# A change to a kernel

A Trainium2 kernel in raw Bass. Each change is traced through the code before it is run; then its result is given, and at the end why.

## The inputs

From the reference program:

~~~python
D_MODEL = 1024
BATCH = 1
SEQ = 512
DEPTH = 4
N_MIXERS = 3
EPS = 1e-6
N_POOL_LAYERS = (DEPTH + 2) // 3
N_GDN_LAYERS = (DEPTH + 1) // 3
N_MLA_LAYERS = DEPTH // 3
POOL_WIDTH = 2 * D_MODEL
POOL_WINDOWS = (2, 4, 8, 16)
POOL_GROUP = POOL_WIDTH // len(POOL_WINDOWS)
GDN_HEADS = 8
GDN_DK = 128
GDN_DV = 256
GDN_CONV = 4
GDN_CHUNK = 64
GDN_QK = GDN_HEADS * GDN_DK
GDN_V = GDN_HEADS * GDN_DV
GDN_CONV_CH = 2 * GDN_QK + GDN_V
GDN_IN = 2 * GDN_QK + 2 * GDN_V + 2 * GDN_HEADS
MLA_HEADS = 16
MLA_NOPE = 128
MLA_ROPE = 64
MLA_V = 128
MLA_Q_LORA = 768
MLA_KV_LORA = 512
MLA_QK = MLA_NOPE + MLA_ROPE
MLA_WIDTH = MLA_HEADS * MLA_V
MLA_IN = MLA_Q_LORA + MLA_KV_LORA + MLA_ROPE + MLA_WIDTH
ROPE_THETA = 10000.0
Q_BLOCK = 128
DEPTH_2 = 2
CHUNK = 64
QBLOCK = 128
MAX_STREAM_OFFSET = 4096
D_SSD = D_MODEL
SSD_HEADDIM = 64
SSD_HEADS = D_SSD // SSD_HEADDIM
SSD_GROUPS = 4
D_STATE = 128
SSD_CONV = 4
SSD_CHUNK = CHUNK
D_CONV = D_MODEL
CONF_KERNEL = 31
DIFF_HEADS = 8
def setup_inputs(seed=0):
    out = dict(first_inputs(seed))
    for name, value in second_inputs(seed + 1).items():
        if name != "x":
            out[name + "_2"] = value
    return out
def setup_inputs(seed=0):
    import zlib
    import numpy as np
    out = dict(_drawn_inputs(seed))
    spreads = {}
    factors = {'pool_scale': 3.197,
     'gdn_norm_g': 4.18,
     'mla_q_norm_g': 8.0,
     'mla_kv_norm_g': 8.0,
     'a_conv_b_2': 2.768,
     'a_d_skip_2': 2.899,
     'a_dw_b_2': 5.383,
     'a_ln_w_2': 4.267,
     'a_ln_b_2': 8.0,
     'c_q_norm_w_2': 5.064,
     'c_k_norm_w_2': 4.475,
     'c_lq1_2': 4.045,
     'c_lk1_2': 7.879,
     'c_lk2_2': 8.0,
     'c_subln_w_2': 3.91}
    for name, (base, spread) in spreads.items():
        noise = np.random.default_rng([zlib.crc32(name.encode()), seed]).standard_normal(out[name].shape)
        drawn = base * np.exp(spread * noise) if base else spread * noise
        out[name] = __import__('jax').numpy.asarray(drawn.astype(out[name].dtype))
    for name, factor in factors.items():
        out[name] = (out[name] * factor).astype(out[name].dtype)
    return out
~~~

## The kernel

This version passes the check below. Parts that the changes do not touch are left out, as marked.

~~~python
import math
from contextlib import ExitStack
import numpy as np
SEQ, D = 512, 1024
P = 128
KD = D // P
EPS = 1e-6
RING = 4
BANKS = 4
SLOT = 1024
DMA_SCRATCH = 1024
LO_PIECE = 256
# ... lines 13 to 25 left out
class Stream:
    def __init__(self, sections):
        self.sec = {}
        slots, banks, tiles, first, next_bank = [0] * RING, [0] * BANKS, 0, 0, 0
# ... lines 30 to 60 left out
    def uses(self, sec, i, j):
        s = self.sec[sec]
        pos, before = s["slot"][j]
# ... lines 64 to 66 left out
    def bank_uses(self, sec, i, j, m):
        s = self.sec[sec]
        b, before, _ = s["tile"][j][m]
# ... lines 70 to 72 left out
        _, _, through = s["tile"][j][m]
# ... lines 74 to 78 left out
        self.at_start, self.after = [], {x: [] for x in flat}
# ... lines 80 to 94 left out
class Steps:
    def __init__(self, sem, counts):
        self.sem, self.counts, self.n = sem, counts, 0
    def turn(self):
        self.n = 0
    def done(self, name):
        self.n += 1
# ... lines 102 to 107 stand in the diff
def program(nc, T, out, counts, layers):
    from concourse import mybir
# ... lines 110 to 126 left out
    with top:
# ... lines 128 to 130 left out
        def sem(name):
            return top.enter_context(nc.semaphore(name))
        def steps(section, *engines):
            return [Steps(sem(f"{section}_{e}"), counts.setdefault((section, e), {})) for e in engines]
        xT = sb("xT", [P, KD, SEQ])
        xh = sb("xh", [P, KD, SEQ], F32R)
        xl = sb("xl", [P, KD, SEQ], F32R)
# ... lines 138 to 140 left out
        R = sb("R", [P, SEQ])
        Rt = sb("Rt", [P, SEQ])
        sq = sb("sq", [P, 2, SEQ])
        cst = sb("cst", [P, 2 * P])
        ident = cst[:, 0:P]
        ones = cst[:, P:2 * P]
        bias = sb("bias", [P, len(BIASES)])
        par = sb("par", [P, PARAMS["end"][1]])
        psum = top.enter_context(nc.psum_tensor("psum", [P, 8, SEQ], F32))
        def gbank(b):
            return psum[:, b, :]
        def wbank(b):
            return psum[:, BANKS + b, :]
        raw_landed = [sem(f"raw_landed{q}") for q in range(RING)]
        hi_ready = [sem(f"hi_ready{q}") for q in range(RING)]
        lo_ready = [sem(f"lo_ready{q}") for q in range(RING)]
        slot_used = [sem(f"slot_used{q}") for q in range(RING)]
        tile_ready = sem("tile_ready")
        bank_taken = [sem(f"bank_taken{b}") for b in range(BANKS)]
        consts_in = sem("consts_in")
        out_stored = sem("out_stored")
# ... lines 162 to 192 left out
        def slot_hi(act, sec, i, j):
# ... lines 194 to 197 left out
            act.activation(whi[:, q, 0:nk * nm * P], raw[:, q, 0:nk * nm * P], ACT.Copy).then_inc(hi_ready[q], 1)
# ... lines 199 to 210 left out
        def product(pe, sec, i, j, m, hi, lo, waits=None, k0=0, k1=None, between=None):
            q = W.pos(sec, j)
            nk, nm = W.sec[sec]["items"][j]
            b = W.bank(sec, j, m)
            k1 = nk if k1 is None else k1
            if m == k0 == 0:
                pe.wait_ge(lo_ready[q], W.uses(sec, i, j) + 2)
            if k0 == 0:
                pe.wait_ge(bank_taken[b], W.bank_uses(sec, i, j, m) + 1)
            for k in range(k0, k1):
                if waits and waits[k]:
                    pe.wait_ge(*waits[k])
                c = (k * nm + m) * P
                pe.matmul(gbank(b), whi[:, q, c:c + P], hi[:, k, :], start=k == 0, stop=False)
                pe.matmul(gbank(b), whi[:, q, c:c + P], lo[:, k, :], start=False, stop=False)
                done = pe.matmul(gbank(b), wlo[:, q, c:c + P], hi[:, k, :], start=False, stop=k == nk - 1)
                if k == nk - 1:
                    done.then_inc(*((slot_used[q], 1) if m == nm - 1 else (tile_ready, 1)))
                if between:
                    between(k)
# ... lines 231 to 235 left out
        def tile_taken(sec, i, j, m):
            return bank_taken[W.bank(sec, j, m)], W.bank_uses(sec, i, j, m) + 2
# ... lines 238 to 241 left out
        def loop(eng, n, body, first=False):
            if first:
                body(0, False)
            if n > 1:
                with eng.Fori(int(first), n - 1) as i:
                    body(i, False)
            body(n - 1, True)
        def param(name):
# ... lines 250 to 255 stand in the diff
            x_landed = [sem(f"x_landed{b}") for b in range(BLOCKS)]
            te, ve = steps("load_x", "tensor", "vector")
# ... lines 258 to 260 left out
                    sp.dma_start(xin[:, :, c], T["x"][0].rearrange("(t p) d -> p t d", p=P)[:, :, c])\
                      .then_inc(x_landed[b], 16)
# ... lines 263 to 317 stand in the diff
                    if k >= 2:
                        act.wait_ge(*te.at(f"sum {k - 2}"))
                    if k == KD:
                        act.wait_ge(*te.at(f"sum {KD - 1}"))
                        act.activation(Rt[:, :], wbank(0), ACT.Ln, bias=bias[:, 0:1], scale=1.0 / D)\
                           .then_inc(*ae.done("ln 1"))
                        act.wait_ge(*ae.at("ln 1"))
                        act.activation(R[:, :], Rt[:, :], ACT.Exp, scale=-0.5).then_inc(*ae.done("R 1"))
                    if k >= KD:
                        act.wait_ge(*ve.at(f"x {k - KD}"))
                    act.activation(sq[:, k % 2, :], xT[:, k % KD, :], ACT.Square).then_inc(*ae.done(f"square {k}"))
                act.wait_ge(*te.at(f"sum {2 * KD - 1}"))
                act.activation(Rt[:, :], wbank(0), ACT.Ln, bias=bias[:, 0:1], scale=1.0 / D)\
                   .then_inc(*ae.done("ln 2"))
                act.wait_ge(*ae.at("ln 2"))
                act.activation(Rt[:, :], Rt[:, :], ACT.Exp, scale=-0.5).then_inc(*ae.done("R 2"))
            def sum_squares(pe, k):
                pe.wait_ge(*ae.at(f"square {k}"))
                pe.matmul(wbank(0), ones, sq[:, k % 2, :], start=k % KD == 0, stop=k % KD == KD - 1)\
                  .then_inc(*te.done(f"sum {k}"))
            def first_product(pe, sec, i, j):
                product(pe, sec, i, j, 0, xh, xl, [ve.at(f"lo {k}") for k in range(KD)],
                        between=lambda k: sum_squares(pe, k))
            def vector(dve):
                dve.wait_ge(*before)
                dve.tensor_tensor(gains[:, :], gain1, gain2, ALU.mult).then_inc(*ve.done("gains"))
                dve.wait_ge(*ve.at("gains"))
                for k in range(KD):
                    dve.tensor_scalar(xh[:, k, :], xT[:, k, :], gains[:, k:k + 1], None, ALU.mult)\
                       .then_inc(*ve.done(f"hi {k}"))
                    dve.wait_ge(*ve.at(f"hi {k}"))
                    dve.scalar_tensor_tensor(out=xl[:, k, :], in0=xT[:, k, :], scalar=gains[:, k:k + 1],
                                             in1=xh[:, k, :].bitcast(F32), op0=ALU.mult, op1=ALU.subtract)\
                       .then_inc(*ve.done(f"lo {k}"))
                dve.wait_ge(*ae.at("R 1"))
                dve.wait_ge(*ve.at(f"lo {KD - 1}"))
# ... lines 354 to 356 left out
                dve.wait_ge(*ae.at("R 2"))
                dve.wait_ge(*ve.at(f"x {KD - 1}"))
                dve.tensor_tensor(R[:, :], R[:, :], Rt[:, :], ALU.mult).then_inc(*ve.done("R"))
                dve.wait_ge(*ve.at("R"))
# ... lines 361 to 363 left out
        def add_to_x(dve, sec, i, j, tiles):
            for m, t in enumerate(tiles):
                add_tile(dve, sec, i, j, m, t)
        def add_tile(dve, sec, i, j, m, t):
            dve.wait_ge(*tile_done(sec, i, j, m))
            dve.tensor_tensor(xT[:, t, :], tile(sec, j, m), xT[:, t, :], ALU.add).then_inc(*taken(sec, j, m))
        def merge(*parts):
            out = {"steps": {}}
            for e in ("sync", "gpsimd", "scalar", "vector", "tensor"):
                fs = [p[e] for p in parts if e in p]
                if fs:
                    out[e] = (lambda fs: lambda eng: [f(eng) for f in fs] and None)(fs)
                ss = [s for p in parts for s in p.get("steps", {}).get(e, [])]
                if ss:
                    out["steps"][e] = ss
            return out
        def pool_layer(n, l):
            nv = norm(n, param(f"norm_g{(0, 3)[l]}"))
# ... lines 382 to 393 left out
            scale = param(f"pool_scale{l}")
            tables_in = sem(f"pool_tables_in{n}")
            ae, ve = steps(f"pool{n}", "scalar", "vector")
            def out_at(g, m):
                return (secs[g + 1], 0, (10 if g < 3 else 0) + m // 2, m % 2)
            def tables(act):
                act.wait_ge(*x_ready_before)
# ... lines 401 to 407 left out
            def scalar(act):
                for g in range(4):
# ... lines 410 to 412 left out
                    for m in range(G):
                        act.wait_ge(*tile_taken(secs[g], 0, 4 + m, 0))
                        act.activation(gate[:, m, :], gate[:, m, :], ACT.Silu).then_inc(*ae.done(f"silu {m}"))
# ... lines 416 to 421 stand in the diff
                    for m in range(KD):
                        product(pe, *out_at(g, m), yh[:, g % 2], yl[:, g % 2],
                                [ve.at(f"y lo {k}", g) for k in range(G)])
                for g in range(4):
                    for j in range(8):
                        if g == j == 0:
                            nv["first product"](pe, secs[0], 0, 0)
# ... lines 429 to 435 left out
            def vector(dve):
# ... lines 437 to 440 left out
                def take_u(g, m):
                    dve.wait_ge(*tile_done(secs[g], 0, m, 0))
                    if g:
                        dve.wait_ge(*ve.at(f"y lo {m}", g - 1))
                    dve.tensor_tensor(u[:, m, :], tile(secs[g], m, 0), R[:, :], ALU.mult).then_inc(*taken(secs[g], m, 0))
# ... lines 446 to 449 left out
                def pooled(g, pair):
                    w = WINDOWS[g]
                    for m in pair:
                        dve.wait_ge(*tile_taken(secs[g], 0, m, 0))
                        dve.tensor_tensor_scan(cum[:, m % 2, PAD:], onesrow[:, :], u[:, m, :], 0.0,
                                               ALU.mult, ALU.add).then_inc(*ve.done(f"cum {m}"))
                    for m in pair:
                        dve.wait_ge(*ve.at(f"cum {m}", g))
                        dve.tensor_tensor(d[:, m % 2, :], cum[:, m % 2, PAD:], cum[:, m % 2, PAD - w:PAD - w + SEQ],
                                          ALU.subtract).then_inc(*ve.done(f"window {m}"))
# ... lines 460 to 463 left out
                    for m in pair:
                        dve.wait_ge(*ve.at(f"head {m}", g))
                        dve.scalar_tensor_tensor(out=u[:, m, :], in0=d[:, m % 2, :], scalar=1.0 / w, in1=u[:, m, :],
                                                 op0=ALU.mult, op1=ALU.subtract).then_inc(*ve.done(f"p {m}"))
                    for m in pair:
                        dve.wait_ge(*ve.at(f"p {m}", g))
                        dve.tensor_copy(ph[:, m, :], u[:, m, :]).then_inc(*ve.done(f"p hi {m}"))
                    for m in pair:
                        dve.wait_ge(*ve.at(f"p hi {m}", g))
                        dve.tensor_tensor(pl[:, m, :], u[:, m, :], ph[:, m, :].bitcast(F32), ALU.subtract)\
                           .then_inc(*ve.done(f"p lo {m}"))
                def gated(g, m):
# ... lines 476 to 478 left out
                    dve.scalar_tensor_tensor(out=u[:, m, :], in0=tile(at[0], at[2], at[3]),
                                             scalar=scale[:, g * G + m:g * G + m + 1], in1=gate[:, m, :],
                                             op0=ALU.mult, op1=ALU.mult).then_inc(*taken(at[0], at[2], at[3]))
                    dve.wait_ge(*tile_taken(*at))
                    dve.tensor_copy(yh[:, g % 2, m, :], u[:, m, :]).then_inc(*ve.done(f"y hi {m}"))
                    dve.wait_ge(*ve.at(f"y hi {m}", g))
                    dve.tensor_tensor(yl[:, g % 2, m, :], u[:, m, :], yh[:, g % 2, m, :].bitcast(F32), ALU.subtract)\
                       .then_inc(*ve.done(f"y lo {m}"))
# ... lines 487 to 492 stand in the diff
                        take_u(g, m)
# ... lines 494 to 499 left out
                        gated(g, m)
# ... lines 501 to 515 stand in the diff
                    for h in range(2):
                        b = (2 * t + h) % BANKS
                        if 2 * t + h >= BANKS:
                            pe.wait_ge(*ve.at(f"y {t - 2} {h}"))
                        for k in range(4):
                            last = pe.transpose(wbank(b)[:, k * P:(k + 1) * P],
                                                xT[:, 4 * h + k, t * P:(t + 1) * P], ident)
# ... lines 523 to 539 left out
        def even_layer(n, l):
            nv = two_norms(n, param("final_g"), param("a_norm_w"))
            sections = [f"ev_{s}{n}" for s in ("dt", "first", "glu", "ssd", "last", "out")]
            dt_sec, first_sec, glu_sec, sec, last_sec, out_sec = sections
# ... lines 544 to 577 left out
            dtb, alog = param("a_dt_bias"), param("a_a_log")
            conv, dw = param("a_conv"), param("a_dw")
            dskip, snw = param("a_d_skip"), param("a_ssd_norm_w")
            lnw, lnb = param("a_ln_w"), param("a_ln_b")
            mask_in = sem("even_mask_in")
            ab, tb, vbs = steps(f"ev_dt{n}", "scalar", "tensor", "vector")
            ag, vg = steps(f"ev_glu{n}", "scalar", "vector")
            ap_, vp = steps(f"ev_prep{n}", "scalar", "vector")
# ... lines 586 to 592 stand in the diff
                return ap.rearrange("p (c n) -> p c n", c=NCH)
            def at(ap, i, per, k=0, w=1):
                return ap[:, ds(i * per + k, w)] if not isinstance(i, int) else ap[:, i * per + k:i * per + k + w]
            def dt_take(dve):
                dve.wait_ge(*tile_done(dt_sec, 0, 0, 0))
                dve.tensor_tensor(tmp[0], tile(dt_sec, 0, 0), R[:, :], ALU.mult).then_inc(*taken(dt_sec, 0, 0))
                dve.memset(Q[:, :], 0.0).then_inc(*vbs.done("Q zero"))
                dve.memset(ue[:, 0:PADU], 0.0).then_inc(*vbs.done("pad of ue"))
                dve.memset(uk[:, :, 0:PADU], 0.0).then_inc(*vbs.done("pads of uk"))
                dve.wait_ge(*vbs.at("pads of uk"))
            def dt_vector(dve):
                q = tmp[0][h16]
                dve.wait_ge(*tile_taken(dt_sec, 0, 0, 0))
# ... lines 606 to 616 left out
                dve.wait_ge(*ab.at("ln u"))
                dve.wait_ge(*vbs.at("1/den"))
                dve.tensor_tensor(tmp[3][h16], tmp[3][h16], tmp[4][h16], ALU.mult).then_inc(*vbs.done("ln/den"))
                dve.wait_ge(*vbs.at("ln/den"))
# ... lines 621 to 630 left out
                dve.memset(tmp[5], 1.0).then_inc(*vbs.done("ones"))
                dve.wait_ge(*vbs.at("ones"))
# ... lines 633 to 636 left out
                for c in range(NCH):
                    s = slice(c * P, (c + 1) * P)
                    dve.wait_ge(*vbs.at(f"cumsum {c}"))
                    dve.tensor_scalar(tmp[4][cs16, s], Q[cs16, s], Q[cs16, c * P + P - 1:(c + 1) * P], None,
                                      ALU.subtract).then_inc(*vbs.done(f"cs-last {c}"))
                dve.tensor_copy(small_[h16, 64:68], Q[cs16, P - 1::P]).then_inc(*vbs.done("last"))
# ... lines 643 to 1056 left out
            def vector(dve):
# ... lines 1058 to 1077 left out
                def out_turn(i, last):
# ... lines 1079 to 1082 left out
                    else:
                        out_vector(dve, 2 * i + 2, 0, lambda m: add_tile(dve, out_sec, i, 2 + m // 4, m % 4, m))
                loop(dve, 2, out_turn)
            def tables(act):
                act.wait_ge(*x_ready_before)
                act.dma_start(mU[:, :], T["gdn_masks"][:, 0:P]).then_inc(mask_in, 16)
            def sync(sp):
                for s in sections:
                    load_slots(s)(sp)
# ... lines 1092 to 1104 stand in the diff
            pre = sb("pre", [P, 4, 3 + SEQ])
            gp = sb("gp", [P, 2, SEQ])
# ... lines 1107 to 1137 left out
            ng = param("gdn_norm_g")
            dtb, alog = param("gdn_dt_bias"), param("gdn_a_log")
# ... lines 1140 to 1142 left out
                [masks[:, 3 + s, :] for s in range(3)]
            masks_in = sem("gdn_masks_in")
# ... lines 1145 to 1151 stand in the diff
                return ap.unsqueeze(1).to_broadcast([P, NCH, P])
            def each(q, i, width=P):
# ... lines 1154 to 1158 left out
            def gate_vector(dve):
                dve.wait_ge(*tile_done(gate_sec, 0, 0, 0))
                dve.tensor_tensor(tmp[0], tile(gate_sec, 0, 0), R[:, :], ALU.mult).then_inc(*taken(gate_sec, 0, 0))
                dve.memset(onesrow[:, :], 1.0).then_inc(*vbs.done("ones"))
                dve.memset(Q[:, :], 0.0).then_inc(*vbs.done("Q zero"))
                dve.wait_ge(*tile_taken(gate_sec, 0, 0, 0))
# ... lines 1165 to 1179 left out
                dve.wait_ge(*ab.at("ln u"))
                dve.wait_ge(*vbs.at("1/den"))
                dve.tensor_tensor(tmp[3][a8], tmp[3][a8], tmp[4][a8], ALU.mult).then_inc(*vbs.done("ln/den"))
                dve.wait_ge(*vbs.at("ln/den"))
# ... lines 1184 to 1422 left out
            def work_vector(dve, i, evac, fill):
# ... lines 1424 to 1508 left out
                for d in range(2):
                    dve.wait_ge(*ae.at(f"o square {d}", i))
# ... lines 1511 to 1519 left out
                for d in range(2):
                    dve.wait_ge(*ve.at(f"y {d}", i))
                    dve.tensor_copy(yh[:, d, :], yf[:, d, :]).then_inc(*ve.done(f"y hi {d}"))
                for d in range(2):
                    dve.wait_ge(*ve.at(f"y hi {d}", i))
                    dve.tensor_tensor(yl[:, d, :], yf[:, d, :], yh[:, d, :].bitcast(F32), ALU.subtract)\
                       .then_inc(*ve.done(f"y lo {d}"))
            def pieces(pe, s, i):
                for t in range(6):
                    for k in range(KD):
                        product(pe, s, i, t, 0, xh, xl, None, k, k + 1)
                        yield
# ... lines 1532 to 1537 stand in the diff
                    dve.wait_ge(*tile_done(s, i, *at))
                    dve.tensor_tensor(xT[:, m, :], tile(s, *at), xT[:, m, :], ALU.add).then_inc(*taken(s, *at))
                return add
            def tensor(pe):
                nv["first product"](pe, gate_sec, 0, 0)
                rest = pieces(pe, first_sec, 0)
                for _ in range((BANKS - 1) * KD):
# ... lines 1545 to 1559 left out
            def scalar(act):
# ... lines 1561 to 1572 left out
                    for j in (6, 7):
                        hi_after(act, sec, i, j, last)
# ... lines 1575 to 1580 stand in the diff
                for t in range(4):
                    evacuate(dve, first_sec, 0, t, 0)
# ... lines 1583 to 1587 left out
                def turn(i, last):
# ... lines 1589 to 1597 left out
                    normalize(dve, i + 1)
                    for m in range(4, 8):
# ... lines 1600 to 1607 stand in the diff
            def sync(sp):
                for s in (gate_sec, first_sec, sec, last_sec):
                    load_slots(s)(sp)
# ... lines 1611 to 1620 stand in the diff
                dve.tensor_copy(a, pos_i).then_inc(*st.done("pos"))
                dve.wait_ge(*st.at("pos"))
# ... lines 1623 to 1633 left out
            else:
# ... lines 1635 to 1638 left out
                act.activation(cosT, m, ACT.Sin, scale=-1.0, bias=bias[:, 2:3]).then_inc(*sa.done("cos"))
        def mla_layer(n, l):
            nv = norm(n, param("norm_g2"))
            c_sec, first_sec, sec, last_sec = f"mla_c{n}", f"mla_first{n}", f"mla{n}", f"mla_last{n}"
            PAIRS, CQ, CKV = 8, 6, 4
# ... lines 1644 to 1674 left out
            xr, xt = sq[:, 0, :], sq[:, 1, :]
            pos_in = sem("mla_pos_in")
            gq, gkv = param("mla_q_norm_g"), param("mla_kv_norm_g")
# ... lines 1678 to 1684 stand in the diff
            def c_slot(t):
                return t if t < CKV else t + 1
            def c_vector(dve):
# ... lines 1688 to 1690 left out
                rotary_tables(dve, None, vbs, ab, "vector", pos_i, cosT[:, :], sinT[:, :], tmp, param("mla_inv"),
# ... lines 1692 to 1696 left out
                def operand(t):
                    q = t >= CKV
                    hi, lo = (qh[:, t - CKV, :], ql[:, t - CKV, :]) if q else (kh[:, t, :], kl[:, t, :])
# ... lines 1700 to 1703 left out
                    dve.tensor_copy(hi, c[:, t, :]).then_inc(*vbs.done(f"c hi {t}"))
                    dve.wait_ge(*vbs.at(f"c hi {t}"))
                    dve.tensor_tensor(lo, c[:, t, :], hi.bitcast(F32), ALU.subtract).then_inc(*vbs.done(f"c lo {t}"))
# ... lines 1707 to 1709 left out
                dve.tensor_tensor(krx, tile(c_sec, CKV, 0), R[:, :], ALU.mult).then_inc(*taken(c_sec, CKV, 0))
# ... lines 1711 to 1714 left out
                dve.wait_ge(*tile_taken(c_sec, 0, CKV, 0))
# ... lines 1716 to 1727 left out
                dve.wait_ge(*vbs.at(f"c lo {CQ + CKV - 1}"))
                dve.memset(qrz[:, :, :], 0.0).then_inc(*vbs.done("q rope 0"))
                dve.wait_ge(*vbs.at("q rope 0"))
            def c_scalar(act):
                rotary_tables(None, act, vbs, ab, "scalar", pos_i, cosT[:, :], sinT[:, :], tmp, None, "scalar")
                for j in range(CKV + 1 + CQ):
# ... lines 1734 to 1737 left out
                    if t >= 2:
                        act.wait_ge(*tb.at(f"sum {t - 2}"))
# ... lines 1740 to 1769 left out
            def in_pieces(pe, s, i, waits=False):
                for t, (j, m) in enumerate(TILES):
                    nk = W.sec[s]["items"][j][0]
                    hi, lo = (kh, kl) if j < 2 else (qh, ql) if j < 5 else (xh, xl)
# ... lines 1774 to 1871 left out
            def work_vector(dve, i, evac):
# ... lines 1873 to 1877 left out
                def normalize(x):
# ... lines 1879 to 1881 left out
                    dve.reciprocal(ri[:, x:x + 1], rs[:, x:x + 1]).then_inc(*ve.done(f"1/sum {x}"))
                    dve.wait_ge(*ve.at(f"1/sum {x}", i))
# ... lines 1884 to 1895 left out
                for hd in range(2):
# ... lines 1897 to 1907 left out
                    dve.tensor_copy(yh[:, hd, :], prob[:, hd, 0:SEQ]).then_inc(*ve.done(f"y hi {hd}"))
                    dve.wait_ge(*ve.at(f"y hi {hd}", i))
                    dve.tensor_tensor(yl[:, hd, :], prob[:, hd, 0:SEQ], yh[:, hd, :].bitcast(F32), ALU.subtract)\
                       .then_inc(*ve.done(f"y lo {hd}"))
                evac(0)
                evac(1)
# ... lines 1914 to 1919 stand in the diff
                    pass
                prep_tensor(pe, first_sec, 0, 0)
# ... lines 1922 to 1931 left out
            def scalar(act):
# ... lines 1933 to 1947 left out
                    for j in (7, 8):
                        hi_after(act, sec, i, j, last)
# ... lines 1950 to 1955 stand in the diff
                for x in range(2):
                    evac_gate(dve, first_sec, 0, x)
                prep_vector(dve, first_sec, 0, 0)
                def turn(i, last):
                    work_vector(dve, i, lambda x: evac_gate(dve, sec, i, x))
                    prep_vector(dve, sec, i, i + 1)
                    for j in (7, 8):
# ... lines 1963 to 1970 stand in the diff
                act.dma_start(mk[:, :, :], T["mla_masks"].rearrange("p (k n) -> p k n", k=2)).then_inc(pos_in, 16)
            def sync(sp):
                for s in (c_sec, first_sec, sec, last_sec):
                    load_slots(s)(sp)
# ... lines 1975 to 1984 stand in the diff
            PAIRS = 4
            SCALE = 64 ** -0.5
# ... lines 1987 to 2010 left out
            pos_in = sem("odd_pos_in")
            wq, wk, subln = param("c_q_norm_w"), param("c_k_norm_w"), param("c_subln_w")
            lams = param("c_lams")
# ... lines 2014 to 2020 stand in the diff
            def tables_vector(dve):
                dve.memset(qz[:, :, :, :], 0.0).then_inc(*vbs.done("q 0"))
# ... lines 2023 to 2025 left out
                rotary_tables(dve, None, vbs, ab, "vector", pos_i, cosT[:, :], sinT[:, :], tmp, param("odd_inv"),
# ... lines 2027 to 2031 left out
                dve.tensor_tensor(lam[:, 5:6], lam[:, 3:4], lam[:, 2:3], ALU.subtract).then_inc(*vbs.done("diff"))
# ... lines 2033 to 2051 left out
            def evac(dve, s, i, t):
# ... lines 2053 to 2055 left out
                dve.tensor_tensor(dst[t], tile(s, j, 0), R[:, :], ALU.mult).then_inc(*taken(s, j, 0))
            def prep_tensor_a(pe, h):
                tp.turn()
                pe.wait_ge(*ve.at("y gated 1", h, 1))
                for x in range(4):
                    pe.wait_ge(*ap_.at(f"square {x}", h))
                    pe.matmul(wbank(x), halves, rr[:, x, :], start=True, stop=True).then_inc(*tp.done(f"sum {x}"))
# ... lines 2063 to 2066 left out
            def prep_scalar(act, s, i, h):
                ap_.turn()
                for x in range(4):
                    act.wait_ge(*tile_taken(s, i, 2 + x, 0))
                    if x == 0:
                        act.wait_ge(*vp.at("rope 3", h, 1))
                    act.activation(rr[:, x, :], xq[:, x, :], ACT.Square).then_inc(*ap_.done(f"square {x}"))
                for x in range(4):
                    act.wait_ge(*tp.at(f"sum {x}", h))
# ... lines 2076 to 2300 left out
            def tables(act):
                act.wait_ge(*x_ready_before)
                act.dma_start(pos_i, T["positions_2"].to_broadcast([P, SEQ])).then_inc(pos_in, 16)
                act.dma_start(mk[:, :, :], T["odd_masks"].rearrange("p (k n) -> p k n", k=3)).then_inc(pos_in, 16)
            def sync(sp):
                for s in (first_sec, sec, last_sec):
                    load_slots(s)(sp)
# ... lines 2308 to 2317 stand in the diff
        small = []
        small.append((cst[:, :], T["consts"]))
        small.append((par[:, :], T["params"]))
        for n, (kind, j) in enumerate(plan):
            with ExitStack() as mine:
                area[0] = mine
                stages.append(STAGE[kind](n, j))
            area[0] = top
        def credit(eng, engine):
            for st in stages:
                for s in st.get("steps", {}).get(engine, []):
                    eng.sem_inc(s.sem, s.counts.get("per turn", 1))
# ... lines 2330 to 2524 left out
    at, parts = 0, small_parameters(A)
# ... lines 2526 to 2559 left out
def kernel(**inputs):
# ... lines 2561 to 2566 left out
    counts = {}
# ... lines 2568 to 2576 left out
~~~

## The check

Each version is built for the chip and then run in the instruction-level simulator with its race detector on. The run must end, and the outputs must be finite and agree with the reference within bounds. A version can fail by a data race, a semaphore race, a deadlock, NaN or inf, wrong values, a read of memory that it has not written, or a refusal by the build. The simulator fills memory that was never written with NaN and refuses most reads of bytes that still belong to an earlier tile.

## Change 1, to the kernel above

~~~diff
--- before.py
+++ after.py
@@ -102,6 +102,8 @@
         assert self.counts.setdefault(name, self.n) == self.n, name
         self.counts["per turn"] = max(self.counts.get("per turn", 0), self.n)
         return self.sem, 1
+    def of(self, name):
+        return self.sem, self.counts.get(name, 1)
     def at(self, name, i=0, ago=0):
         per = self.counts.get("per turn", 1)
         return self.sem, self.counts.get(name, 1) + (i - ago + 1) * per
@@ -250,6 +252,7 @@
             c0, c1 = PARAMS[name]
             return par[:, c0:c1]
         x_ready = []
+        tails = {}
         def load_x(n, j):
             xin = sb("xin", [P, NCH, D])
             BLOCKS = 4
@@ -263,55 +266,92 @@
             def tensor(pe):
                 for k in range(KD):
                     pe.wait_ge(x_landed[k * BLOCKS // KD], 16)
-                    if k >= BANKS:
-                        pe.wait_ge(*ve.at(f"x {k - BANKS}"))
+                    if k >= 3:
+                        pe.wait_ge(*ve.at(f"x {k - 3}"))
                     for t in range(NCH):
-                        last = pe.transpose(wbank(k % BANKS)[:, t * P:(t + 1) * P],
+                        last = pe.transpose(wbank(1 + k % 3)[:, t * P:(t + 1) * P],
                                             xin[:, t, k * P:(k + 1) * P], ident)
                     last.then_inc(*te.done(f"x {k}"))
             def vector(dve):
                 for k in range(KD):
                     dve.wait_ge(*te.at(f"x {k}"))
-                    dve.tensor_copy(xT[:, k, :], wbank(k % BANKS)).then_inc(*ve.done(f"x {k}"))
-            x_ready.append(ve.at(f"x {KD - 1}"))
+                    dve.tensor_copy(xT[:, k, :], wbank(1 + k % 3)).then_inc(*ve.done(f"x {k}"))
+                    behind("vector", dve, n, k)
+            x_ready.append([ve.at(f"x {k}") for k in range(KD)])
             return {"sync": sync, "tensor": tensor, "vector": vector, "steps": {"tensor": [te], "vector": [ve]}}
-        def norm(n, gain):
+        def norm(n, gain, summed=False):
             ae, te, ve = steps(f"norm{n}", "scalar", "tensor", "vector")
             before = x_ready[-1]
+            then = []
+            emitted = {"scalar": 0, "vector": 0, "tensor": 0}
+            def tile_scalar(act, m):
+                emitted["scalar"] = m + 1
+                act.wait_ge(*before[m])
+                act.activation(xh[:, m, :], xT[:, m, :], ACT.Copy, scale=gain[:, m:m + 1]).then_inc(*ae.done(f"hi {m}"))
+                if m >= 2:
+                    act.wait_ge(*(ve.of(f"summed {max(1, m - 2)}") if summed else te.of(f"sum {m - 2}")))
+                act.activation(sq[:, m % 2, :], xT[:, m, :], ACT.Square).then_inc(*ae.done(f"square {m}"))
+            def lo(dve, k):
+                dve.wait_ge(*before[k])
+                dve.wait_ge(*ae.of(f"hi {k}"))
+                dve.scalar_tensor_tensor(out=xl[:, k, :], in0=xT[:, k, :], scalar=gain[:, k:k + 1],
+                                         in1=xh[:, k, :].bitcast(F32), op0=ALU.mult, op1=ALU.subtract)\
+                   .then_inc(*ve.done(f"lo {k}"))
+            def tile_vector(dve, m):
+                emitted["vector"] = m + 1
+                if m:
+                    lo(dve, m - 1)
+                if summed and m >= 2:
+                    dve.wait_ge(*ae.of(f"square {m - 1}"))
+                    if m > 2:
+                        dve.wait_ge(*ve.of(f"summed {m - 2}"))
+                    dve.tensor_tensor(Rt[:, :], sq[:, 0, :] if m == 2 else Rt[:, :], sq[:, (m - 1) % 2, :], ALU.add)\
+                       .then_inc(*ve.done(f"summed {m - 1}"))
+            def sum_squares(pe, k):
+                emitted["tensor"] = k + 1
+                pe.wait_ge(*ae.of(f"square {k}"))
+                pe.matmul(wbank(0), ones, sq[:, k % 2, :], start=k == 0, stop=k == KD - 1).then_inc(*te.done(f"sum {k}"))
+            def tile_tensor(pe, m):
+                if not summed and m >= 3:
+                    sum_squares(pe, m - 3)
             def scalar(act):
-                act.wait_ge(*before)
-                for k in range(KD):
-                    if k >= 2:
-                        act.wait_ge(*te.at(f"sum {k - 2}"))
-                    act.activation(sq[:, k % 2, :], xT[:, k, :], ACT.Square).then_inc(*ae.done(f"square {k}"))
-                act.wait_ge(*te.at(f"sum {KD - 1}"))
+                for m in range(emitted["scalar"], KD):
+                    tile_scalar(act, m)
+                for load in then:
+                    load(act)
+                act.wait_ge(*te.of(f"sum {KD - 1}"))
                 act.activation(Rt[:, :], wbank(0), ACT.Ln, bias=bias[:, 0:1], scale=1.0 / D)\
                    .then_inc(*ae.done("ln"))
-                act.wait_ge(*ae.at("ln"))
+                act.wait_ge(*ae.of("ln"))
                 act.activation(R[:, :], Rt[:, :], ACT.Exp, scale=-0.5).then_inc(*ae.done("R"))
-            def sum_squares(pe, k):
-                pe.wait_ge(*ae.at(f"square {k}"))
-                pe.matmul(wbank(0), ones, sq[:, k % 2, :], start=k == 0, stop=k == KD - 1)\
-                  .then_inc(*te.done(f"sum {k}"))
             def first_product(pe, sec, i, j):
-                product(pe, sec, i, j, 0, xh, xl, [ve.at(f"lo {k}") for k in range(KD)],
-                        between=lambda k: sum_squares(pe, k))
+                first = emitted["tensor"]
+                def between(k):
+                    if not summed and k >= first:
+                        sum_squares(pe, k)
+                for k in range(KD):
+                    product(pe, sec, i, j, 0, xh, xl, [ve.of(f"lo {k}") for k in range(KD)], k, k + 1)
+                    between(k)
+                if summed:
+                    pe.wait_ge(*ve.of(f"summed {KD - 2}"))
+                    pe.matmul(wbank(0), ones, Rt[:, :], start=True, stop=False)
+                    pe.wait_ge(*ae.of(f"square {KD - 1}"))
+                    pe.matmul(wbank(0), ones, sq[:, (KD - 1) % 2, :], start=False, stop=True)\
+                      .then_inc(*te.done(f"sum {KD - 1}"))
             def vector(dve):
-                dve.wait_ge(*before)
-                for k in range(KD):
-                    dve.tensor_scalar(xh[:, k, :], xT[:, k, :], gain[:, k:k + 1], None, ALU.mult)\
-                       .then_inc(*ve.done(f"hi {k}"))
-                    dve.wait_ge(*ve.at(f"hi {k}"))
-                    dve.scalar_tensor_tensor(out=xl[:, k, :], in0=xT[:, k, :], scalar=gain[:, k:k + 1],
-                                             in1=xh[:, k, :].bitcast(F32), op0=ALU.mult, op1=ALU.subtract)\
-                       .then_inc(*ve.done(f"lo {k}"))
-                dve.wait_ge(*ae.at("R"))
-            return {"scalar": scalar, "vector": vector, "steps": {"scalar": [ae], "tensor": [te], "vector": [ve]},
-                    "first product": first_product}
+                for m in range(emitted["vector"], KD):
+                    tile_vector(dve, m)
+                lo(dve, KD - 1)
+                dve.wait_ge(*ae.of("R"))
+            tails[n] = {"scalar": tile_scalar, "vector": tile_vector, "tensor": tile_tensor}
+            return {"scalar": scalar, "vector": vector, "first product": first_product, "then": then}
+        def behind(engine, eng, n, m):
+            if n + 1 in tails:
+                tails[n + 1][engine](eng, m)
         def two_norms(n, gain1, gain2):
             ae, te, ve = steps(f"norms{n}", "scalar", "tensor", "vector")
             gains = sb("gains", [P, KD])
-            before = x_ready[-1]
+            before = x_ready[-1][-1]
             def scalar(act):
                 act.wait_ge(*before)
                 for k in range(2 * KD):
@@ -416,6 +456,8 @@
                     for j in range(8, len(W.sec[secs[g]]["items"])):
                         hi_after(act, secs[g], 0, j, True)
                 for j in range(4):
+                    for m in (2 * j, 2 * j + 1):
+                        behind("scalar", act, n, m)
                     hi_after(act, secs[4], 0, j, True)
             def tensor(pe):
                 def out_products(g):
@@ -487,6 +529,8 @@
                 def add_out(g):
                     for m in range(KD):
                         add_tile(dve, *out_at(g, m), m)
+                        if g == 3:
+                            behind("vector", dve, n, m)
                 for g in range(4):
                     ve.turn()
                     for m in range(G):
@@ -501,15 +545,16 @@
                     if g:
                         add_out(g - 1)
                 add_out(3)
-            x_ready_before = x_ready[-1]
-            x_ready.append(tile_taken(*out_at(3, KD - 1)))
+            x_ready_before = x_ready[-1][-1]
+            x_ready.append([tile_taken(*out_at(3, m)) for m in range(KD)])
             me = {"sync": sync, "gpsimd": gpsimd, "scalar": scalar, "tensor": tensor, "vector": vector,
                   "steps": {"scalar": [ae], "vector": [ve]}}
-            return merge({"scalar": tables}, nv, me)
+            nv["then"].append(tables)
+            return merge(nv, me)
         def store_x(n, l):
             y = sb("y", [P, 2, D])
             te, ve = steps("store_x", "tensor", "vector")
-            before = x_ready[-1]
+            before = x_ready[-1][-1]
             def tensor(pe):
                 pe.wait_ge(*before)
                 for t in range(NCH):
@@ -586,7 +631,7 @@
             ae, te, ve = steps(sec, "scalar", "tensor", "vector")
             al, tl, vl = steps(f"ev_ln{n}", "scalar", "tensor", "vector")
             az, vz = steps(f"ev_z{n}", "scalar", "vector")
-            x_ready_before = x_ready[-1]
+            x_ready_before = x_ready[-1][-1]
             h16 = slice(0, 16)
             cs16 = slice(32, 48)
             def chunks(ap):
@@ -1092,13 +1137,13 @@
             def gpsimd(pool):
                 for s in sections:
                     split_slots(s)(pool)
-            x_ready.append(tile_taken(out_sec, 1, 3, 3))
+            x_ready.append([tile_taken(out_sec, 1, 2 + m // 4, m % 4) for m in range(KD)])
             me = {"sync": sync, "gpsimd": gpsimd, "scalar": scalar, "tensor": tensor, "vector": vector,
                   "steps": {"scalar": [ab, ag, ap_, ae, al, az], "tensor": [tb, te, tl],
                             "vector": [vbs, vg, vp, ve, vl, vz]}}
             return merge({"scalar": tables}, nv, me)
         def gdn_layer(n, l):
-            nv = norm(n, param("norm_g1"))
+            nv = norm(n, param("norm_g1"), True)
             gate_sec, first_sec, sec, last_sec = f"gdn_ba{n}", f"gdn_first{n}", f"gdn{n}", f"gdn_last{n}"
             H, DK = 8, 128
             DV = 256
@@ -1145,7 +1190,7 @@
             ab, tb, vbs = steps(f"gdn_gate{n}", "scalar", "tensor", "vector")
             ap_, tp, vp = steps(f"gdn_prep{n}", "scalar", "tensor", "vector")
             ae, te, ve = steps(sec, "scalar", "tensor", "vector")
-            x_ready_before = x_ready[-1]
+            x_ready_before = x_ready[-1][-1]
             def chunks(ap):
                 return ap.rearrange("p (c n) -> p c n", c=NCH)
             def over(ap):
@@ -1532,6 +1577,8 @@
             def out_tensor(pe, s, i, h, j):
                 for m in range(KD):
                     product(pe, s, i, j + m // 4, m % 4, yh, yl, [ve.at(f"y lo {k}", h) for k in range(2)])
+                    if s == last_sec:
+                        behind("tensor", pe, n, m)
             def adds_of(dve, s, i, j):
                 def add(m):
                     at = (j + m // 4, m % 4)
@@ -1575,6 +1622,8 @@
                 loop(act, H - 1, turn)
                 work_scalar(act, H - 1, lambda k: None)
                 for j in (0, 1):
+                    for m in range(4 * j, 4 * j + 4):
+                        behind("scalar", act, n, m)
                     hi_after(act, last_sec, 0, j, True)
             def vector(dve):
                 gate_vector(dve)
@@ -1600,8 +1649,9 @@
                         add(m)
                 loop(dve, H - 1, turn)
                 work_vector(dve, H - 1, lambda t: None, lambda: None)
-                for j in (0, 1):
-                    add_to_x(dve, last_sec, 0, j, range(4 * j, 4 * j + 4))
+                for m in range(KD):
+                    add_tile(dve, last_sec, 0, m // 4, m % 4, m)
+                    behind("vector", dve, n, m)
             def tables(act):
                 act.wait_ge(*x_ready_before)
                 act.dma_start(masks[:, :, :], T["gdn_masks"].rearrange("p (k n) -> p k n", k=6)).then_inc(masks_in, 16)
@@ -1611,10 +1661,11 @@
             def gpsimd(pool):
                 for s in (gate_sec, first_sec, sec, last_sec):
                     split_slots(s)(pool)
-            x_ready.append(tile_taken(last_sec, 0, 1, 3))
+            x_ready.append([tile_taken(last_sec, 0, m // 4, m % 4) for m in range(KD)])
             me = {"sync": sync, "gpsimd": gpsimd, "scalar": scalar, "tensor": tensor, "vector": vector,
                   "steps": {"scalar": [ab, ap_, ae], "tensor": [tb, tp, te], "vector": [vbs, vp, ve]}}
-            return merge({"scalar": tables}, nv, me)
+            nv["then"].append(tables)
+            return merge(nv, me)
         def rotary_tables(dve, act, st, sa, which, pos_i, cosT, sinT, tmp, inv, engine):
             a, k, m = tmp
             if engine == "vector":
@@ -1678,7 +1729,7 @@
             ab, tb, vbs = steps(f"mla_c{n}", "scalar", "tensor", "vector")
             ap_, tp, vp = steps(f"mla_prep{n}", "scalar", "tensor", "vector")
             ae, te, ve = steps(sec, "scalar", "tensor", "vector")
-            x_ready_before = x_ready[-1]
+            x_ready_before = x_ready[-1][-1]
             TILES = [(0, 0), (0, 1), (1, 0), (1, 1), (2, 0), (3, 0), (4, 0), (5, 0), (6, 0)]
             off_q = [sum(range(t + 1)) * P for t in range(NCH)]
             off_k = [sum(NCH - u for u in range(t)) * P for t in range(NCH)]
@@ -1914,6 +1965,8 @@
             def out_tensor(pe, s, i, h, j):
                 for m in range(KD):
                     product(pe, s, i, j + m // 4, m % 4, yh, yl, [ve.at(f"y lo {k}", h) for k in range(2)])
+                    if s == last_sec:
+                        behind("tensor", pe, n, m)
             def tensor(pe):
                 c_tensor(pe)
                 for _ in in_pieces(pe, first_sec, 0, True):
@@ -1950,6 +2003,8 @@
                 loop(act, PAIRS - 1, turn)
                 work_scalar(act, PAIRS - 1, lambda t: None, lambda j: None)
                 for j in (0, 1):
+                    for m in range(4 * j, 4 * j + 4):
+                        behind("scalar", act, n, m)
                     hi_after(act, last_sec, 0, j, True)
             def vector(dve):
                 c_vector(dve)
@@ -1963,8 +2018,9 @@
                         add_to_x(dve, sec, i, j, range(4 * (j - 7), 4 * (j - 7) + 4))
                 loop(dve, PAIRS - 1, turn)
                 work_vector(dve, PAIRS - 1, lambda x: None)
-                for j in (0, 1):
-                    add_to_x(dve, last_sec, 0, j, range(4 * j, 4 * j + 4))
+                for m in range(KD):
+                    add_tile(dve, last_sec, 0, m // 4, m % 4, m)
+                    behind("vector", dve, n, m)
             def tables(act):
                 act.wait_ge(*x_ready_before)
                 act.dma_start(pos_i, T["positions"].to_broadcast([P, SEQ])).then_inc(pos_in, 16)
@@ -1975,10 +2031,11 @@
             def gpsimd(pool):
                 for s in (c_sec, first_sec, sec, last_sec):
                     split_slots(s)(pool)
-            x_ready.append(tile_taken(last_sec, 0, 1, 3))
+            x_ready.append([tile_taken(last_sec, 0, m // 4, m % 4) for m in range(KD)])
             me = {"sync": sync, "gpsimd": gpsimd, "scalar": scalar, "tensor": tensor, "vector": vector,
                   "steps": {"scalar": [ab, ap_, ae], "tensor": [tb, tp, te], "vector": [vbs, vp, ve]}}
-            return merge({"scalar": tables}, nv, me)
+            nv["then"].append(tables)
+            return merge(nv, me)
         def odd_layer(n, l):
             nv = norm(n, param("c_norm_w"))
             first_sec, sec, last_sec = f"odd_first{n}", f"odd{n}", f"odd_last{n}"
@@ -2014,7 +2071,7 @@
             ab, tb, vbs = steps(f"odd_tables{n}", "scalar", "tensor", "vector")
             ap_, tp, vp = steps(f"odd_prep{n}", "scalar", "tensor", "vector")
             ae, te, ve = steps(sec, "scalar", "tensor", "vector")
-            x_ready_before = x_ready[-1]
+            x_ready_before = x_ready[-1][-1]
             off_q = [sum(range(t + 1)) * P for t in range(NCH)]
             off_k = [sum(NCH - u for u in range(t)) * P for t in range(NCH)]
             X = [(hd, t, m) for hd in range(2) for t in range(NCH) for m in range(2)]
@@ -2308,10 +2365,11 @@
             def gpsimd(pool):
                 for s in (first_sec, sec, last_sec):
                     split_slots(s)(pool)
-            x_ready.append(tile_taken(last_sec, 0, 1, 3))
+            x_ready.append([tile_taken(last_sec, 0, m // 4, m % 4) for m in range(KD)])
             me = {"sync": sync, "gpsimd": gpsimd, "scalar": scalar, "tensor": tensor, "vector": vector,
                   "steps": {"scalar": [ab, ap_, ae], "tensor": [tb, tp, te], "vector": [vbs, vp, ve]}}
-            return merge({"scalar": tables}, nv, me)
+            nv["then"].append(tables)
+            return merge(nv, me)
         STAGE = {"load": load_x, "pool": pool_layer, "gdn": gdn_layer, "mla": mla_layer, "even": even_layer,
                  "odd": odd_layer, "store": store_x}
         stages = []
~~~

### Trace

1. The hunks in order.
- `Steps.of`: a bare count with no turn term.
- `tails = {}`.
- `load_x`: transposes go to `wbank(1 + k % 3)`, reuse waits on `x {k - 3}`, vector gets `behind`, and `x_ready` becomes a list of 8.
- `norm`: rewritten per tile. ScalarE writes `xh` and `sq`, VectorE writes `xl` and, if `summed`, `Rt`; TensorE writes `wbank(0)`. Its "steps" entry is gone.
- `two_norms`, `store_x`, and each `x_ready_before`: index `[-1][-1]`.
- Pool, gdn, mla: `behind` calls in the tails; tables move into `nv["then"]`.
- Even, odd: list-valued `x_ready`; odd's tables also move into `then`.
- Gdn: `norm(..., True)`.

2. Do counts still match without credits? `credit` adds "per turn" only for semaphores listed in "steps", and `at` adds `(i - ago + 1) * per`. Norm semaphores are no longer listed, and every wait on norm's `ae`, `te`, `ve` is now `of`, including `ve.of(f"lo {k}")` in `first_product`. Thresholds equal raw increments. Load, pool and `two_norms` keep both credit and `at`. This is consistent.

3. Is each tile emitted exactly once? `emitted` is kept per engine. Load calls only vector `behind`, so pool's norm has vector 8, scalar 0, tensor 0. ScalarE then runs 0..7, and `first = 0` gives sums 0..7. Gdn into mla: `tile_tensor` runs for m = 0..7 and issues sums 0..4, leaving `emitted["tensor"] = 5`; `between` issues 5, 6, 7. Pool into gdn: `summed` makes the tensor part empty. Even has no key in `tails`, so pool's second tail adds nothing. Odd follows even and emits everything itself. No name is doubled or lost.

4. Can load into pool lock? VectorE order is x0; x1, lo0; x2, lo1; x3, lo2; x4, lo3. ScalarE order is hi0, square0, hi1, square1, hi2, wait sum 0, square2, hi3. So lo3 needs sum 0. TensorE issues sum 0 only after all eight transposes; transpose 7 waits `x 4`. The copy x4 stands before lo3 in VectorE's stream, so transpose 7 is released. Then product k=0 needs lo0, sum 0 needs square0, hi3 follows, then lo3 and x5. At the end, square7 needs sum 5, whose product needs lo5 and hi5, both earlier. No cycle forms. With four banks cycling the last wait would also be x3, so three banks is the tighter case and it clears.

5. PSUM in load: transposes use wbanks 1, 2, 3; k=3 reuses wbank 1 after x0 is copied, k=7 reuses wbank 2 after x4. `wbank(0)` belongs to the sums. ScalarE and VectorE do not meet in one bank here.

6. Gdn into mla, and mla into pool. TensorE after product m issues sum m-3, which waits square m-3. That needs tile m-3 added, and sum m-5, already issued. Product m needs its bank from tile m-4; VectorE adds it, with at most lo(m-5) in front, which needs hi(m-5). Trip m=3: sum 0 needs square0. Trip m=7: sum 4 needs square4, which needs sum 2. Both clear.
Does ScalarE block on square7? It waits sum 5, issued inside the next layer's first product, while `hi_after(act, last_sec, 0, 1, True)` stands behind it. If `hi_after` refills the slot of item j with the item four later, the order 7, 8, L0, L1, N0, N1 (mla) gives N0 from the turn's item 7, already issued. L0 and L1 give N2 and N3, not needed by the first product. The body of `hi_after` is left out; RING = 4 supports this reading.

7. Pool into gdn. ScalarE square m waits `summed {max(1, m - 2)}`. Slot check: square2 overwrites square0, consumed by summed 1; square3 overwrites square1, also summed 1; square4 waits summed 2; square7 waits summed 5. VectorE emits summed 1 at m=2 with `sq[:, 0, :]` as first input and square1 as second, summed 6 at m=7. It waits square m-1, and VectorE FIFO plus that wait covers square0. `Rt` holds squares 0..6; TensorE adds square7. Total is eight tiles, each once. At m=7, square6 needs summed 4, already present. The value is right, and no TensorE event is needed inside the tail.

8. Is the early write of `Rt` safe against the old readers? Pool's `Exp` read `Rt` before raising "R", which pool's VectorE waited on. `Ln` later overwrites `Rt` after "sum 7", issued after the matmul that reads it. Ordered.

9. Early writes to `xh` and `xl` against older matmuls: ScalarE hi m waits `before[m]`, the taken increment of add m, which followed `tile_done` of the last section's product. The Trainium skill's TensorE page states that matmuls complete in program order, so every older product reading `xh` is complete. `xl` has the same chain. `sq`, aliased in mla as `xr, xt`, is rewritten only after tile 0 is added, behind `y lo`. Prep work for the last pair stands earlier.

10. Sums in `wbank(0)` during a tail: could an older reader remain? Sum 0 waits square0, which follows older ScalarE reads (its queue is strict FIFO per the skill) and VectorE's add, which follows older VectorE reads. Closed for both readers.

11. Reused area memory: tail work touches only `xh`, `xl`, `sq`, `Rt`, `xT`, `par` and `ones` in SBUF, all outside the stage area. Tables DMAs still start with `x_ready_before`, the last tile taken. They precede the wait on sum 7, whose completion does not need them. VectorE's use of the tables comes after "R". No cycle.

12. `before[m]` indices: pool `out_at(3, m)`; gdn and mla `(m // 4, m % 4)`, same as the new `add_tile` calls; even `2 + m // 4, m % 4`, whose m=7 gives the old (3, 3). The last even turn's body is left out, but the non-last call uses this shape.

13. Operand legality: `ACT.Copy` with `scale=gain[:, m:m + 1]` and F32R output. The skill's ScalarE page allows a [128,1] pointer scale; its activation tables page says Copy gets its own operand handling without forbidding one. `xl` is formed from the actual stored `xh`, so any rounding difference is absorbed. `Rt` as moving operand has the same dtype family as `sq`.

14. Weighing. No fault met. The riskiest new access is square7's wait on sum 5 across the layer boundary, closed by hi5 and square5 standing before that wait and by N0 being converted earlier. The remaining doubt is in the left-out `hi_after` and builder handling of Copy with a pointer scale. The forecast is a pass.

Verdict before the run: it passes the check (chance of passing: 77 in 100).

### Result

The version passed the check. It also gave the right result on a Trainium2 chip.

## Why change 1 passed

A near version failed with a data race:

~~~text
PsumBankConflict: PSUM bank conflict (core 0): PE WRITE(psum) and the earlier DVE READ(psum) both use PSUM bank 4, partitions 0-31, and nothing orders them: the earlier instruction is DVE instruction #8 and engine PE is only synchronized with DVE instructions through #6.
Prior Instruction I-4541 : DVE TensorCopy wait:S[load_x_tensor]>=13 out=[dt.float32@xT_set+2048:[[4096, 128], [1, 512]]] in=[dt.float32@psum_set+2048:[[4096, 128], [1, 512]]]  update:S[load_x_vector]++1
[cut]
~~~

From that version to this one:

~~~diff
--- before.py
+++ after.py
@@ -267,8 +267,8 @@
                 for k in range(KD):
                     pe.wait_ge(x_landed[k * BLOCKS // KD], 16)
-                    if k >= BANKS:
-                        pe.wait_ge(*ve.at(f"x {k - BANKS}"))
+                    if k >= 3:
+                        pe.wait_ge(*ve.at(f"x {k - 3}"))
                     for t in range(NCH):
-                        last = pe.transpose(wbank(k % BANKS)[:, t * P:(t + 1) * P],
+                        last = pe.transpose(wbank(1 + k % 3)[:, t * P:(t + 1) * P],
                                             xin[:, t, k * P:(k + 1) * P], ident)
                     last.then_inc(*te.done(f"x {k}"))
@@ -276,5 +276,5 @@
                 for k in range(KD):
                     dve.wait_ge(*te.at(f"x {k}"))
-                    dve.tensor_copy(xT[:, k, :], wbank(k % BANKS)).then_inc(*ve.done(f"x {k}"))
+                    dve.tensor_copy(xT[:, k, :], wbank(1 + k % 3)).then_inc(*ve.done(f"x {k}"))
                     behind("vector", dve, n, k)
             x_ready.append([ve.at(f"x {k}") for k in range(KD)])
~~~

The place most easily broken is PSUM bank 4, `wbank(0)`, where loading x overlaps the first norm. `lo(dve, k)` now waits on `before[k]`, so the first product and `sum_squares(pe, 0)` can start while VectorE still copies later x tiles. The message places that copy at `xT_set+2048`, which is x 4 (4 × 512). It reads `psum_set+2048`, bank 4.

VectorE's order is x0, x1, lo0, x2, lo1, x3, lo2, x4, so x4 is the eighth instruction and x3 the sixth. With `wbank(k % BANKS)`, the last transpose waited only on `x 3`, which matches "only synchronized with DVE instructions through #6". Sum 0 needs lo0 (third) and square 0, neither of which covers x4. The PE write is likely sum 0; the message does not name it.

In this version `wbank(1 + k % 3)` keeps every load transpose and copy in banks 5 to 7, so bank 4 is left to the sums. The reuse wait `ve.at(f"x {k - 3}")` fits the cycle of three: k=3 waits x 0, k=7 waits x 4. The deciding rule, from the message, is that a PE write and a DVE read of one bank and the same partitions must be ordered. The Trainium skill's PSUM page states the hazard for the chip per bank and quadrant.

The trace in hindsight. The forecast was right. Step 5 decided it: load uses `wbank` 1 to 3 and `wbank(0)` belongs to the sums. It did not trace what sharing bank 4 would cause.

Step 4, "With four banks cycling the last wait would also be x3", is false in its "also": here the last wait is `x 4`, as the same step says earlier, and only the four-bank cycle makes it `x 3`.

Step 6, "at most lo(m-5) in front", is false: `tile_vector(m)` issues lo(m-1) after add m, so the latest one before add m-4 is lo(m-6). Step 7, "VectorE FIFO plus that wait covers square0", reaches a true conclusion but credits VectorE's queue with a part it does not play: the wait's count on `ae` alone already includes square 0's increment, raised earlier on ScalarE.

Step 6 also rested on the left-out body of `hi_after` for slot order. The result settles that doubt as to deadlock, and step 13's doubt about `ACT.Copy` with a pointer scale, in the build, the simulator and on the chip.

To carry over. When a norm's wait for the whole of x is split into waits per tile, list the PSUM banks that the earlier stage still reads. Check that every matmul of the next stage that can start early writes none of them, or waits for that bank's last reader.
